# A change to a kernel

A Trainium2 kernel in raw Bass. Each change is traced through the code before it is run; then its result is given, and at the end why.

## The inputs

From the reference program:

~~~python
D_MODEL = 1024
BATCH = 1
SEQ = 256
DEPTH = 1
CHUNK = 64
MIX_WIDTH = D_MODEL
RET_WIDTH = MIX_WIDTH // 2
RWKV_WIDTH = MIX_WIDTH - RET_WIDTH
RET_HEADS = 4
RET_HEAD_DIM = RET_WIDTH // RET_HEADS
RWKV_HEAD_DIM = 64
RWKV_HEADS = RWKV_WIDTH // RWKV_HEAD_DIM
DECAY_LORA = 64
AAA_LORA = 64
GATE_LORA = 128
RWKV_COLS = 3 * RWKV_WIDTH + DECAY_LORA + AAA_LORA + GATE_LORA
IN_COLS = 4 * RET_WIDTH + RWKV_COLS
N_GROUPS = 4
EXPERTS_PER_GROUP = 8
N_EXPERTS = N_GROUPS * EXPERTS_PER_GROUP
TOP_K = 2
D_EXPERT = 512
MOE_BLOCK = 128
ROPE_BASE = 10000.0
NORM_EPS = 1e-6
RET_GN_EPS = 1e-5
RWKV_GN_EPS = 64e-5
HEAD_DIM = 64
MOBA_HEADS = 8
MOBA_WIDTH = MOBA_HEADS * HEAD_DIM
MOBA_BLOCK = 256
MOBA_TOPK = 3
MOBA_Q_CHUNK = 16
DIFF_HEADS = 4
DIFF_QK_DIM = HEAD_DIM
DIFF_V_DIM = 2 * HEAD_DIM
DIFF_WIDTH = DIFF_HEADS * DIFF_V_DIM
MIX_WIDTH_2 = MOBA_WIDTH + DIFF_WIDTH
IN_COLS_2 = sum(IN_SPLITS)
ATTN_Q_BLOCK = 128
ROPE_THETA = 10000.0
EPS = 1e-6
NEG_INF = -1e30
def setup_inputs(seed=0):
    out = dict(first_inputs(seed))
    for name, value in second_inputs(seed + 1).items():
        if name != "x":
            out[name + "_2"] = value
    return out
def setup_inputs(seed=0):
    import zlib
    import numpy as np
    out = dict(_drawn_inputs(seed))
    spreads = {}
    factors = {'ret_gn_gain': 2.711,
     'rwkv_k_k': 4.481,
     'b_route_group': 3.996,
     'attn_norm_2': 4.662,
     'q_norm_moba_2': 8.0,
     'k_norm_moba_2': 8.0,
     'q_norm_diff_2': 8.0,
     'k_norm_diff_2': 8.0,
     'lambda_q1_2': 3.144,
     'lambda_k2_2': 8.0,
     'moba_out_gain_2': 181.793,
     'diff_out_gain_2': 200.0,
     'ffn_norm_2': 174.021}
    for name, (base, spread) in spreads.items():
        noise = np.random.default_rng([zlib.crc32(name.encode()), seed]).standard_normal(out[name].shape)
        drawn = base * np.exp(spread * noise) if base else spread * noise
        out[name] = __import__('jax').numpy.asarray(drawn.astype(out[name].dtype))
    for name, factor in factors.items():
        out[name] = (out[name] * factor).astype(out[name].dtype)
    return out
~~~

## The kernel

This version passes the check below. Parts that the changes do not touch are left out, as marked.

~~~python
from contextlib import ExitStack
import numpy as np
import concourse.bass as bass
from concourse import mybir
F32 = mybir.dt.float32
U32 = mybir.dt.uint32
ALU = mybir.AluOpType
ACT = mybir.ActivationFunctionType
AX = mybir.AxisListType
P = 128
T = 256
TT = T // P
D = 1024
K = D // P
EPS = 1e-6
RET_HEADS, RET_DIM = 4, 128
# ... lines 17 to 21 left out
GROUPS, PER_GROUP = 4, 8
# ... lines 23 to 28 stand in the diff
NEG = -1e30
# ... lines 30 to 40 left out
ROWS1 = {"ret_gain": (0, 512), "rw_gain": (512, 512), "route_bias": (1024, 36)}
# ... lines 42 to 44 left out
N_ROWS2 = 2688
SLOT = 4096
RING = 0
RING_SLOTS = 3
SPARE = RING_SLOTS * SLOT
WORK = 4 * SLOT
MORE = WORK + 16384
KEPT = MORE + 12288
END = 53200
class Order:
    def __init__(self, sem):
        self.sem, self.n = sem, 0
    def step(self, ins):
        ins.then_inc(self.sem, 1)
        self.n += 1
        return ins
    def settle(self, eng):
        eng.wait_ge(self.sem, self.n)
class Banks:
    def __init__(self, kernel, name, banks):
        self.banks = [kernel.psum[b] for b in banks]
        self.filled = kernel.sem(name + "_filled")
        self.emptied = kernel.sem(name + "_emptied")
    def free(self, pe, job):
        if job >= len(self.banks):
            pe.wait_ge(self.emptied, job - len(self.banks) + 1)
        return self.banks[job % len(self.banks)]
    def ready(self, eng, job):
        eng.wait_ge(self.filled, job + 1)
        return self.banks[job % len(self.banks)]
class Kernel:
    def __init__(self, nc, ctx, ins, out):
        self.nc, self.ctx, self.ins, self.out = nc, ctx, ins, out
        self.mem = ctx.enter_context(nc.sbuf_tensor("mem", [P, END], F32))
        self.psum = [ctx.enter_context(nc.psum_tensor(f"bank{i}", [P, 512], F32)) for i in range(8)]
        self.part_sems = []
        self.vec = Order(self.lasting_sem("vector_order"))
        self.place_kept()
        self.landed = [self.lasting_sem(f"slot{i}_landed") for i in range(6)]
        self.x_landed, self.const_landed = self.lasting_sem("x_landed"), self.lasting_sem("const_landed")
        self.loads = [0] * 6
# ... lines 86 to 91 left out
        self.first_half = len(self.chunks)
        self.chunks += [(i["w_in_2"][c], 512) for c in range(6)] + [(i["w_out_2"][c], 512) for c in range(2)]
        self.chunks += [(i["peer_query"][c], 512) for c in range(4)]
    def sem(self, name):
        handle = self.nc.alloc_semaphore(name=name)
        self.part_sems.append(handle)
        return handle
    def lasting_sem(self, name):
        return self.ctx.enter_context(self.nc.semaphore(name))
# ... lines 101 to 113 left out
    def place_kept(self):
        self.cursor = KEPT
        def keep(*shape):
            ap = self.at(self.cursor, *shape)
            self.cursor += int(np.prod(shape))
            return ap
# ... lines 120 to 126 stand in the diff
        self.slot_j = keep(T)
        self.slot_g = keep(T)
        self.lt = keep(4)
    def col(self, name):
        o, n = COLS[name]
        return self.cols[:, o:o + n]
    def slot_of(self, c):
        return c % RING_SLOTS
    def issue(self, sync, upto):
        while self.issued < min(upto, len(self.chunks)):
            c = self.issued
            if c >= RING_SLOTS and not self.first_half <= c < self.first_half + RING_SLOTS:
                sync.wait_ge(*self.used_by[c - RING_SLOTS])
            src, n = self.chunks[c]
            s = self.slot_of(c)
            sync.dma_start(self.at(RING + s * SLOT, K, n), src).then_inc(self.landed[s], 16)
            self.loads[s] += 1
            self.issued += 1
    def plan_chunk(self, c):
        s = self.slot_of(c)
        n = sum(1 for b in range(c + 1) if self.slot_of(b) == s)
        if c >= self.first_half:
            n += EXPERTS // 2
        return s, 16 * n
    def chunk(self, pe, c):
# ... lines 152 to 160 stand in the diff
        turned = Banks(self, name + "_turned", [0, 1, 2, 3])
        order = self.vec
        with nc.Block() as block:
            if first:
                @block.sync
                def _(sync):
                    self.load_first(sync)
            @block.scalar
            def _(act):
                if first:
                    act.wait_ge(self.x_landed, 16)
                for t in range(TT):
                    act.activation(scaled[:, t, :], h[:, t, :], ACT.Square, accum_out=ss[:, t:t + 1]).then_inc(squares, 1)
                act.wait_ge(mean_ready, 1)
                act.activation(root, ms, ACT.Sqrt).then_inc(root_ready, 1)
            @block.vector
            def _(vec):
                vec.wait_ge(squares, TT)
                vec.tensor_scalar(ms, ss, 1.0 / D, EPS, ALU.mult, ALU.add).then_inc(mean_ready, 1)
# ... lines 180 to 182 left out
                for t in range(TT):
                    vec.tensor_scalar(scaled[:, t, :], h[:, t, :], rstd[:, t:t + 1], None, ALU.mult).then_inc(scaled_ready, 1)
# ... lines 185 to 187 left out
                for job in range(2 * TT):
                    t, half = divmod(job, 2)
# ... lines 190 to 194 left out
            def _(pe):
                if first:
                    pe.wait_ge(self.const_landed, 16 * self.n_const)
                for job in range(2 * TT):
                    t, half = divmod(job, 2)
# ... lines 200 to 208 left out
        for dst, src in self.consts:
            sync.dma_start(dst, src).then_inc(self.const_landed, 16)
        self.issue(sync, RING_SLOTS)
    def place_first(self):
        i = self.ins
        at = self.at
# ... lines 215 to 236 left out
        self.rows1 = at(SPARE + 2564, N_ROWS1)
# ... lines 238 to 261 left out
        self.state = at(c + 1746, 4, RW_DIM)
# ... lines 263 to 269 stand in the diff
        self.n_const = len(self.consts)
    def project_first(self):
        nc, xT = self.nc, self.xT
        tokens = Banks(self, "project_tokens", [0, 1, 2, 3])
        features = Banks(self, "project_features", [4, 5, 6, 7])
        raw_used, pad_ready = self.sem("raw_used"), self.sem("raw_pad_ready")
# ... lines 276 to 278 left out
        order = self.vec
# ... lines 280 to 284 left out
        with nc.Block() as block:
            @block.sync
            def _(sync):
                self.issue(sync, 8 + 2)
            @block.tensor
            def _(pe):
                for c in range(4):
                    w = self.chunk(pe, c)
                    for t in range(TT):
# ... lines 294 to 297 left out
                        last.then_inc(tokens.filled, 1)
# ... lines 299 to 350 left out
        nc, ident = self.nc, self.ident
        turned = Banks(self, "ret_turned", [0, 1])
# ... lines 353 to 356 left out
        scores.emptied = p_ready
        v = self.qkvg[:, 2]
        order = self.vec
# ... lines 360 to 448 left out
        order = self.vec
# ... lines 450 to 554 left out
        nc, ident = self.nc, self.ident
        turned = Banks(self, "rwkv_turned", [0, 1, 2, 3])
# ... lines 557 to 561 left out
            def _(pe):
                for job in range(4 * TT):
                    which, t = divmod(job, TT)
                    bank = turned.free(pe, job)
                    for b in range(4):
                        last = pe.transpose(bank[:, b * P:(b + 1) * P], sources[which](b, t), ident)
                    last.then_inc(turned.filled, 1)
            @block.scalar
            def _(act):
                for job in range(4 * TT):
                    which, t = divmod(job, TT)
                    bank = turned.ready(act, job)
                    act.activation(targets[which][:, t], bank[:, :].rearrange("p (h d) -> p h d", h=8),
                                   ACT.Copy).then_inc(turned.emptied, 1)
# ... lines 576 to 584 left out
        scores.emptied = masked
        order = self.vec
# ... lines 587 to 695 left out
            def _(pool):
                for g in range(GROUPS_):
                    pool.wait_ge(masked, 6 * (g + 1))
                    for level in range(LEVELS):
                        pool.tensor_tensor(self.u_n[:, level], self.u_b[:, :, 0:P],
                                           self.mask_level[:, level, :].unsqueeze(1).broadcast_to([P, 4, P]),
                                           ALU.mult).then_inc(level_masks, 1)
# ... lines 703 to 757 left out
        order = self.vec
# ... lines 759 to 780 left out
            def _(act):
                act.wait_ge(var_ready, 1)
                act.activation(self.stat[:, 4, :], self.stat[:, 3, :], ACT.Sqrt).then_inc(root_ready, 1)
# ... lines 784 to 845 left out
    def project_out(self, name, first_chunk, upto):
        nc, h, xT, ident, mixed = self.nc, self.h, self.xT, self.ident, self.mixed
        turned = Banks(self, name + "_turned", [0, 1])
# ... lines 849 to 851 left out
        with nc.Block() as block:
            @block.sync
            def _(sync):
                self.issue(sync, upto)
            @block.tensor
            def _(pe):
                for job in range(2 * TT):
                    t, half = divmod(job, 2)
# ... lines 860 to 863 left out
                    last.then_inc(turned.filled, 1)
                pe.wait_ge(turned.emptied, 2 * TT)
                for c in range(2):
                    w = self.chunk(pe, first_chunk + c)
                    for t in range(TT):
# ... lines 869 to 872 left out
                        last.then_inc(sums.filled, 1)
            @block.scalar
            def _(act):
                for job in range(2 * TT):
                    t, half = divmod(job, 2)
                    bank = turned.ready(act, job)
                    act.activation(xT[:, 4 * half:4 * half + 4, t * P:(t + 1) * P],
                                   bank[:, :].rearrange("p (k t) -> p k t", k=4), ACT.Copy).then_inc(turned.emptied, 1)
            @block.vector
            def _(vec):
                for job in range(2 * TT):
                    c, t = divmod(job, TT)
                    bank = sums.ready(vec, job)
                    part = h[:, t, c * 512:(c + 1) * 512]
# ... lines 887 to 904 stand in the diff
        route_landed = self.sem("route_landed")
        logits_ready, exp_in, exp_out, pair_in, pair_out = (
            self.sem("route_" + n) for n in ("logits", "exp_in", "exp_out", "pair_in", "pair_out"))
# ... lines 908 to 914 stand in the diff
            return s[:, n, 0:TT * width].rearrange("p (t x) -> p t x", t=TT)
        gmax, shifted, gexp, gsum, gprob = tile_view(0, 1), tile_view(1, 4), tile_view(2, 4), tile_view(3, 1), tile_view(4, 1)
        equal, count, chosen, ones = tile_view(5, 4), tile_view(6, 4), tile_view(7, 4), s[:, 8, 0:4]
        product, inside, best = tile_view(9, 32), tile_view(10, 8), tile_view(11, 8)
# ... lines 919 to 930 stand in the diff
                for t in range(TT):
                    for k in range(K):
# ... lines 933 to 965 stand in the diff
                    order.step(vec.tensor_tensor(logits[:, t, :], self.psum[t][:, 0:36], self.rows1[:, o:o + n], ALU.add))
                order.settle(vec)
                order.step(vec.tensor_reduce(gmax, logits[:, :, 0:GROUPS], AX.X, ALU.max))
                order.settle(vec)
                wide = gmax.broadcast_to([P, TT, GROUPS])
                order.step(vec.tensor_tensor(equal, logits[:, :, 0:GROUPS], wide, ALU.is_equal))
                vec.tensor_tensor(shifted, logits[:, :, 0:GROUPS], wide, ALU.subtract).then_inc(exp_in, 1)
# ... lines 973 to 995 left out
                    order.step(vec.max_index(index[:, t], best[:, t], inside[:, t]))
# ... lines 997 to 1002 stand in the diff
                order.step(vec.reciprocal(w0, denom))
# ... lines 1004 to 1008 left out
                for t in range(TT):
                    for n, (pick, w) in enumerate(((pick0, w0), (pick1, w1))):
                        order.step(vec.tensor_scalar(pick[:, t], self.iota8, index_f[:, t, n:n + 1], w[:, t], ALU.is_equal,
                                                     ALU.mult))
                order.settle(vec)
# ... lines 1014 to 1141 stand in the diff
        ss, ms, root, rstd = (self.small[:, i * 2:i * 2 + 2] for i in range(4))
# ... lines 1143 to 1148 stand in the diff
                    act.activation(junk[:, t, :], h[:, t, :], ACT.Square, accum_out=ss[:, t:t + 1]).then_inc(squares, 1)
                act.wait_ge(mean_ready, 1)
                act.activation(root, ms, ACT.Sqrt).then_inc(root_ready, 1)
            @block.vector
            def _(vec):
                vec.wait_ge(squares, TT)
                vec.tensor_scalar(ms, ss, 1.0 / D, EPS, ALU.mult, ALU.add).then_inc(mean_ready, 1)
# ... lines 1156 to 1163 left out
        at = self.at
# ... lines 1165 to 1183 left out
    def project_second(self):
        nc, xT = self.nc, self.xT
        first = self.first_half
# ... lines 1187 to 1191 left out
        order = self.vec
# ... lines 1193 to 1199 left out
            def _(sync):
                self.issue(sync, first + 8)
# ... lines 1202 to 1212 left out
            def _(act):
                act.wait_ge(exp_in, 1)
                act.activation(lam_exp, dots, ACT.Exp).then_inc(exp_out, 1)
                for job in range(6 * TT):
                    bank = tokens.ready(act, job)
                    act.activation(self.qkv2[:, job // TT, job % TT, :], bank[:, :], ACT.Copy).then_inc(tokens.emptied, 1)
                act.wait_ge(mean_ready, 1)
                act.activation(root, ms, ACT.Sqrt).then_inc(root_ready, 1)
# ... lines 1221 to 1272 left out
        nc, ident = self.nc, self.ident
        turned = Banks(self, "attn_turned", [0, 1, 2, 3])
# ... lines 1275 to 1288 left out
        order = self.vec
# ... lines 1290 to 1436 left out
        at = self.at
# ... lines 1438 to 1461 left out
        nc, xT = self.nc, self.xT
        first = self.first_half + 8
# ... lines 1464 to 1470 left out
            def _(sync):
                sync.dma_start(self.sub_keys, self.ins["sub_keys"]).then_inc(keys_landed, 16)
                self.issue(sync, first + 4)
# ... lines 1474 to 1506 left out
        order = self.vec
        exp_in, exp_out, chosen = self.sem("gate_exp_in"), self.sem("gate_exp_out"), self.sem("peer_chosen")
        turned = Banks(self, "slots_turned", [0, 1, 2, 3])
# ... lines 1510 to 1582 left out
            def _(act):
                act.wait_ge(exp_in, TT)
                act.activation(self.gates, self.gates, ACT.Exp).then_inc(exp_out, 1)
                for job in range(3):
                    bank = turned.ready(act, job)
                    dst = (self.slot_i, self.slot_j, self.slot_g)[job]
                    act.activation(dst, bank[:, 0:T], ACT.Copy).then_inc(turned.emptied, 1)
            @block.tensor
            def _(pe):
                pe.wait_ge(chosen, 1)
                for job in range(3):
                    bank = turned.free(pe, job)
                    for t in range(TT):
                        src = self.gates[:, t, :] if job == 2 else self.slot_index[:, job, t, :]
                        last = pe.transpose(bank[:, t * P:(t + 1) * P], src, self.ident)
                    last.then_inc(turned.filled, 1)
    def peer_dense(self):
        nc = self.nc
        BODY, QUAD = 16, 4
        hot_ready, product_done, spread = (self.sem("dense_" + n) for n in ("one_hots", "products", "spread"))
# ... lines 1603 to 1606 left out
            def _(sync):
                for q in range(2):
                    sync.dma_start(self.down_ring[q], self.ins["peer_down"][q]).then_inc(self.down_landed[q], 16)
                    sync.dma_start(self.up_ring[q], self.ins["peer_up"][q]).then_inc(self.up_landed[q], 16)
# ... lines 1611 to 1652 left out
    def peer_experts(self):
        nc, xT = self.nc, self.xT
        acc = [[self.psum[2 * t + n] for n in range(2)] for t in range(TT)]
        hid = [self.psum[4 + n] for n in range(4)]
        hid_ready, gelu_ready, gated_ready, out_done, all_done = (
            self.sem("peer_" + n) for n in ("hidden", "gelu", "gated", "out", "all"))
        zero_again, summed, stored = self.sem("zeros_again"), self.sem("peer_summed"), self.sem("stored")
        pairs = NKEYS // 2
        zeros = self.at(MORE + 11776, 320).bitcast(mybir.dt.bfloat16)
        with nc.Block() as block:
# ... lines 1663 to 1730 left out
            def _(vec):
                vec.memset(zeros, 0.0).then_inc(zero_again, 1)
# ... lines 1733 to 1743 left out
                vec.wait_ge(all_done, 1)
                for t in range(TT):
                    for c in range(2):
                        part = self.h[:, t, c * 512:(c + 1) * 512]
                        vec.tensor_tensor(part, part, acc[t][c][:, :], ALU.add).then_inc(summed, 1)
def build(nc, ins, out):
    with ExitStack() as ctx:
# ... lines 1751 to 1757 left out
        k.rwkv_units()
# ... lines 1759 to 1765 stand in the diff
        k.final_norm()
# ... lines 1767 to 1779 left out
def shape_constants():
# ... lines 1781 to 1795 left out
    half = RET_DIM // 2
# ... lines 1797 to 1808 left out
    ret = np.concatenate([m[:, 0:P, :], m[:, P:T, P:T]], 2).transpose(1, 0, 2).astype(f)
    inv2 = f(1.0) / (f(10000.0) ** (np.arange(0, M_DIM, 2, dtype=f) / f(M_DIM)))
# ... lines 1811 to 1817 stand in the diff
    import numpy as np
# ... lines 1819 to 1822 left out
    def row(v):
# ... lines 1824 to 1858 left out
    ins = {n: nc.dram_tensor(n, v.shape, F32, kind="ExternalInput").ap() for n, v in arrays.items()}
# ... lines 1860 to 1863 left out
~~~

## The check

Each version is built for the chip and then run in the instruction-level simulator with its race detector on. The run must end, and the outputs must be finite and agree with the reference within bounds. A version can fail by a data race, a semaphore race, a deadlock, NaN or inf, wrong values, a read of memory that it has not written, or a refusal by the build. The simulator fills memory that was never written with NaN and refuses most reads of bytes that still belong to an earlier tile.

## Change 1, to the kernel above

~~~diff
--- before.py
+++ after.py
@@ -23,6 +23,8 @@
 EXPERTS = GROUPS * PER_GROUP
 FF = 512
 FT = FF // P
+PAIRS = EXPERTS // 2
+SLOTS_E = 64
 M_HEADS, M_DIM = 8, 64
 F_HEADS, F_DIM = 4, 128
 LAMBDA_INIT = 0.2
@@ -120,7 +122,10 @@
         self.h = keep(TT, D)
         self.xT = keep(K, T)
         self.ident = keep(P)
-        self.iota = keep(P)
+        self.iota_all = keep(2 * P + 1)
+        self.iota = self.iota_all[:, 0:P]
+        self.slot_number = self.iota_all[:, P:P + 1]
+        self.up_to = self.iota_all[:, P + 1:]
         self.cols = keep(N_COLS)
         self.small = keep(64)
         self.slot_i = keep(T)
@@ -152,9 +157,9 @@
         s, value = self.plan_chunk(c)
         pe.wait_ge(self.landed[s], value)
         return self.at(RING + s * SLOT, K, self.chunks[c][1])
-    def rms_to_features(self, name, gain, first=False):
+    def rms_to_features(self, name, gain, first=False, scaled_at=WORK):
         nc, h, xT, ident = self.nc, self.h, self.xT, self.ident
-        scaled = self.at(WORK, TT, D)
+        scaled = self.at(scaled_at, TT, D)
         ss, ms, root, rstd = (self.small[:, i * 2:i * 2 + 2] for i in range(4))
         squares, mean_ready, root_ready, scaled_ready = (
             self.sem(f"{name}_{x}") for x in ("squares", "mean", "root", "scaled"))
@@ -263,7 +268,7 @@
         self.bonus = at(c + 2002, TT, RW_HEADS)
         self.stat = at(c + 2018, 12, 16)
         assert c + 2210 <= END, c + 2210
-        self.consts = [(self.cols, i["cols"]), (self.ident, i["ident"]), (self.iota, i["iota"]),
+        self.consts = [(self.cols, i["cols"]), (self.ident, i["ident"]), (self.iota_all, i["iota"]),
                        (at(c, 1730), i["const1"]), (self.carry, i["carry"]),
                        (self.ret_decay, i["ret_decay"]), (at(MORE + 1024 * 9, 1024), i["lora_up"]),
                        (self.rows1, i["rows1"].partition_broadcast(P))]
@@ -887,18 +892,30 @@
                     vec.tensor_tensor(part, part, bank[:, :], ALU.add).then_inc(sums.emptied, 1)
     def place_experts(self):
         at = self.at
+        self.pick = at(WORK + 8192, TT, PAIRS, P)
+        self.put = at(WORK + 12288, PAIRS, T)
+        self.normed = at(MORE, TT, D)
+        self.gathered = at(MORE + 2048, K, P)
+        self.gate_up = at(MORE + 3072, 2, 512)
+        self.hid = at(MORE + 4096, 2, FT, SLOTS_E)
+        self.slot_out = at(MORE + 4608, D)
+        self.silu_s = at(MORE + 5632, FT, SLOTS_E)
+        self.sum_t = at(MORE + 2048, K, T)
         self.expert_w = at(WORK + 8192, EXPERTS, T)
         self.hidden = at(MORE, 2, FT, T)
         self.silu = at(MORE + 2048, 2, T)
-        o = MORE + 2560
+        self.rows2 = at(MORE + 5900, N_ROWS2)
+        self.const2 = at(MORE + 5900 + N_ROWS2, 256)
+        o = MORE + 5900 + N_ROWS2 + 256
         self.route = at(o, K, 36)
         self.logits = at(o + 288, TT, 36)
-        self.small_moe = at(o + 360, 24, 64)
-        self.weights_t = at(o + 1896, T)
-        self.zeros = at(o + 2152, 320).bitcast(mybir.dt.bfloat16)
-        self.rows2 = at(MORE + 6144, N_ROWS2)
-        self.const2 = at(MORE + 6144 + N_ROWS2, 256)
+        self.small_moe = at(o + 360, 29, 64)
+        self.weights_t = at(o + 2216, 2, T)
+        self.zeros = at(o + 2728, 320).bitcast(mybir.dt.bfloat16)
+        self.ones = at(o + 3048, P)
+        self.over_flag = at(o + 3176, 1)
         self.iota8 = self.iota[:, 0:8]
+        self.weights_left = self.at(o + 3177, TT, EXPERTS)
     def route_tokens(self):
         nc = self.nc
         s = self.small_moe
@@ -908,7 +925,8 @@
         weights_ready, weights_t_ready = self.sem("route_weights"), self.sem("route_weights_t")
         zeros_ready = self.zeros_ready = self.sem("zeros_ready")
         turned_ready = self.sem("route_turned")
-        spread = Banks(self, "spread", [4, 5, 6, 7])
+        spread_w, spread_n = Banks(self, "spread_weights", [4, 5]), Banks(self, "spread_slots", [6, 7])
+        counts_ready, chosen_ready = self.sem("slot_counts"), self.sem("chosen_experts")
         order = self.vec
         logits = self.logits
         def tile_view(n, width):
@@ -919,12 +937,16 @@
         index, index_f = tile_view(12, 8).bitcast(U32), tile_view(13, 8)
         diff, ratio, denom, w0, w1 = (tile_view(14 + n, 1) for n in range(5))
         pick0, pick1 = tile_view(19, 8), tile_view(20, 8)
-        weights = tile_view(21, 32)
+        weights, weights_all = tile_view(21, 32), self.weights_left
+        mask, running, slot, fits = (tile_view(22 + n, 32) for n in range(4))
+        picked, biggest = tile_view(26, 8), s[:, 27, 0:1]
         with nc.Block() as block:
             @block.sync
             def _(sync):
                 sync.dma_start(self.route, self.ins["route"]).then_inc(route_landed, 16)
-                self.load_expert(sync, 0, 0, None)
+                for e in range(2):
+                    for n in range(3):
+                        self.load_weight(sync, 0, e, n)
             @block.tensor
             def _(pe):
                 pe.wait_ge(route_landed, 16)
@@ -933,33 +955,46 @@
                         last = pe.matmul(self.psum[t][:, 0:36], self.xT[:, k, t * P:(t + 1) * P], self.route[:, k, :],
                                          start=(k == 0), stop=(k == K - 1))
                     last.then_inc(logits_ready, 1)
+                pe.wait_ge(chosen_ready, TT)
+                pe.matmul(self.psum[3][:, 0:32], self.up_to, mask[:, 0, :], start=True, stop=True)
+                pe.matmul(self.psum[3][:, 32:64], self.up_to, mask[:, 1, :], start=True, stop=False)
+                pe.matmul(self.psum[3][:, 32:64], self.ones, mask[:, 0, :], start=False, stop=True)
+                pe.matmul(self.psum[3][:, 64:96], self.ones, mask[:, 0, :], start=True, stop=False)
+                pe.matmul(self.psum[3][:, 64:96], self.ones, mask[:, 1, :], start=False,
+                          stop=True).then_inc(counts_ready, 1)
                 pe.wait_ge(weights_ready, TT)
-                for t in range(TT):
-                    last = pe.transpose(self.psum[2][0:EXPERTS, t * P:(t + 1) * P], weights[:, t, :], self.ident)
+                for which, src in enumerate((weights, slot)):
+                    for t in range(TT):
+                        last = pe.transpose(self.psum[2][0:EXPERTS, (which * TT + t) * P:(which * TT + t + 1) * P],
+                                            src[:, t, :], self.ident)
                 last.then_inc(turned_ready, 1)
                 pe.wait_ge(weights_t_ready, 1)
-                for job in range(EXPERTS // 2):
-                    bank = spread.free(pe, job)
-                    for n in range(2):
-                        e = 2 * job + n
-                        last = pe.matmul(bank[:, n * T:(n + 1) * T],
-                                         self.ident[0:EXPERTS, e:e + 1].broadcast_to([EXPERTS, P]),
-                                         self.weights_t[0:EXPERTS, :], start=True, stop=True)
-                    last.then_inc(spread.filled, 1)
+                for job in range(PAIRS // 2):
+                    for which, stage in enumerate((spread_w, spread_n)):
+                        bank = stage.free(pe, job)
+                        for n in range(2):
+                            q = 2 * job + n
+                            for parity in range(2):
+                                e = 2 * q + parity
+                                row = self.ident[0:EXPERTS, e:e + 1].broadcast_to([EXPERTS, 64])
+                                last = pe.matmul(bank[64 * parity:64 * parity + 64, n * T:(n + 1) * T], row,
+                                                 self.weights_t[0:EXPERTS, which, :], start=True, stop=True)
+                        last.then_inc(stage.filled, 1)
             @block.scalar
             def _(act):
                 act.wait_ge(exp_in, 1)
                 act.activation(gexp, shifted, ACT.Exp).then_inc(exp_out, 1)
                 act.wait_ge(pair_in, 1)
                 act.activation(ratio, diff, ACT.Exp).then_inc(pair_out, 1)
-                for job in range(EXPERTS // 2):
-                    bank = spread.ready(act, job)
-                    act.activation(self.expert_w[:, 2 * job:2 * job + 2, :], bank[:, :].rearrange("p (n t) -> p n t", n=2),
-                                   ACT.Copy).then_inc(spread.emptied, 1)
+                for job in range(PAIRS // 2):
+                    bank = spread_w.ready(act, job)
+                    act.activation(self.put[:, 2 * job:2 * job + 2, :], bank[:, :].rearrange("p (n t) -> p n t", n=2),
+                                   ACT.Copy).then_inc(spread_w.emptied, 1)
             @block.vector
             def _(vec):
                 vec.memset(self.zeros, 0.0).then_inc(zeros_ready, 1)
                 order.step(vec.memset(ones, 1.0))
+                order.step(vec.memset(self.ones, 1.0))
                 o, n = ROWS1["route_bias"]
                 for t in range(TT):
                     vec.wait_ge(logits_ready, t + 1)
@@ -997,6 +1032,18 @@
                 vec.tensor_tensor(diff, best[:, :, 1:2], best[:, :, 0:1], ALU.subtract).then_inc(pair_in, 1)
                 order.settle(vec)
                 order.step(vec.tensor_copy(index_f, index))
+                order.settle(vec)
+                for t in range(TT):
+                    for n, pick in enumerate((pick0, picked)):
+                        order.step(vec.tensor_scalar(pick[:, t], self.iota8, index_f[:, t, n:n + 1], None, ALU.is_equal))
+                order.settle(vec)
+                order.step(vec.tensor_tensor(picked, picked, pick0, ALU.add))
+                order.settle(vec)
+                for t in range(TT):
+                    vec.tensor_tensor(mask[:, t].rearrange("p (g e) -> p g e", g=GROUPS),
+                                      picked[:, t].unsqueeze(1).broadcast_to([P, GROUPS, PER_GROUP]),
+                                      chosen[:, t].unsqueeze(2).broadcast_to([P, GROUPS, PER_GROUP]),
+                                      ALU.mult).then_inc(chosen_ready, 1)
                 vec.wait_ge(pair_out, 1)
                 order.step(vec.tensor_scalar(denom, ratio, 1.0, None, ALU.add))
                 order.settle(vec)
@@ -1014,128 +1061,213 @@
                 order.step(vec.tensor_tensor(pick0, pick0, pick1, ALU.add))
                 order.settle(vec)
                 for t in range(TT):
-                    vec.tensor_tensor(weights[:, t].rearrange("p (g e) -> p g e", g=GROUPS),
-                                      pick0[:, t].unsqueeze(1).broadcast_to([P, GROUPS, PER_GROUP]),
-                                      chosen[:, t].unsqueeze(2).broadcast_to([P, GROUPS, PER_GROUP]),
-                                      ALU.mult).then_inc(weights_ready, 1)
+                    order.step(vec.tensor_tensor(weights_all[:, t].rearrange("p (g e) -> p g e", g=GROUPS),
+                                                 pick0[:, t].unsqueeze(1).broadcast_to([P, GROUPS, PER_GROUP]),
+                                                 chosen[:, t].unsqueeze(2).broadcast_to([P, GROUPS, PER_GROUP]), ALU.mult))
+                vec.wait_ge(counts_ready, 1)
+                running_in = self.psum[3][:, 0:64].rearrange("p (t e) -> p t e", t=TT)
+                order.step(vec.tensor_tensor(running, running_in, mask, ALU.mult))
+                order.step(vec.tensor_reduce(biggest, self.psum[3][:, 64:96], AX.X, ALU.max))
+                order.settle(vec)
+                order.step(vec.tensor_scalar(self.over_flag.bitcast(mybir.dt.int32), biggest, float(SLOTS_E), None, ALU.is_gt))
+                order.step(vec.tensor_scalar(fits, running, float(SLOTS_E), None, ALU.is_le))
+                order.step(vec.tensor_scalar(slot, running, -1.0, None, ALU.add))
+                order.settle(vec)
+                vec.tensor_tensor(weights, weights_all, fits, ALU.mult).then_inc(weights_ready, 1)
+                vec.wait_ge(weights_ready, 1)
+                vec.tensor_tensor(weights_all, weights_all, weights, ALU.subtract).then_inc(weights_ready, 1)
+                for t in range(TT):
+                    for q in range(PAIRS):
+                        for n in range(2):
+                            order.step(vec.tensor_scalar(self.pick[:, t, q, n * 64:(n + 1) * 64], self.iota[:, 0:64],
+                                                         slot[:, t, 2 * q + n:2 * q + n + 1], None, ALU.is_equal))
                 vec.wait_ge(turned_ready, 1)
-                vec.tensor_copy(self.weights_t[0:EXPERTS, :], self.psum[2][0:EXPERTS, 0:T]).then_inc(weights_t_ready, 1)
-    def load_expert(self, sync, e, parity, used):
-        for n, name in enumerate(("w_gate", "w_up", "w_down")):
-            s = 3 * parity + n
-            if used is not None and n != 1:
-                sync.wait_ge(*used[n // 2])
-            dst = self.at(RING + s * SLOT, FT, D) if n == 2 else self.at(RING + s * SLOT, K, FF)
-            sync.dma_start(dst, self.ins[name][e]).then_inc(self.landed[s], 16)
-            if isinstance(e, int):
-                self.loads[s] += 1
+                vec.tensor_copy(self.weights_t[0:EXPERTS].rearrange("p a t -> p (a t)"),
+                                self.psum[2][0:EXPERTS, :]).then_inc(weights_t_ready, 1)
+                for job in range(PAIRS // 2):
+                    vec.wait_ge(spread_w.emptied, job + 1)
+                    bank = spread_n.ready(vec, job)
+                    put = self.put[:, 2 * job:2 * job + 2, :].rearrange("p n t -> p (n t)")
+                    vec.scalar_tensor_tensor(out=put, in0=bank[:, :], scalar=self.slot_number, in1=put,
+                                             op0=ALU.is_equal, op1=ALU.mult).then_inc(spread_n.emptied, 1)
+    def load_weight(self, sync, q, parity, n):
+        s = 3 * parity + n
+        dst = self.at(RING + s * SLOT, FT, D) if n == 2 else self.at(RING + s * SLOT, K, FF)
+        src = self.ins[("w_gate", "w_up", "w_down")[n]][q * 2 + parity]
+        sync.dma_start(dst, src).then_inc(self.landed[s], 16)
     def experts(self):
-        nc, xT = self.nc, self.xT
-        acc = [[self.psum[2 * t + n] for n in range(2)] for t in range(TT)]
-        gu = [self.psum[4 + f] for f in range(FT)]
-        base = list(self.loads)
-        for s in range(3):
-            base[s] -= 1
-        gu_ready, silu_ready, gu_used, hidden_ready, down_done = (
-            self.sem("experts_" + n) for n in ("gate_up", "silu", "gate_up_used", "hidden", "down"))
-        all_done = self.sem("experts_all_done")
+        nc, ident = self.nc, self.ident
+        acc = [self.psum[n] for n in range(4)]
+        wide = [self.psum[4], self.psum[5]]
+        gu_bank, turn_bank = self.psum[6], self.psum[7]
+        base = [self.loads[s] for s in range(6)]
+        for s in range(6):
+            self.loads[s] += PAIRS
+        (gather_ready, gather_used, gu_ready, gu_used, turn_ready, silu_ready, hid_ready, down_ready, down_used,
+         scatter_done, all_done, sum_ready) = (self.sem("pair_" + n) for n in (
+            "gathered", "gathered_used", "gate_up", "gate_up_used", "turned", "silu", "hidden", "down", "down_used",
+            "scattered", "all", "sum_copied"))
+        back = Banks(self, "sum_turned", [4, 5])
         rows_landed = self.rows2_landed = self.sem("rows2_landed")
+        gain = self.col("norm2")
         order = self.vec
         def slot(s, *shape):
             return self.at(RING + s * SLOT, *shape)
         with nc.Block() as block:
             @block.sync
             def _(sync):
-                self.load_expert(sync, 1, 1, None)
                 sync.dma_start(self.rows2, self.ins["rows2"].partition_broadcast(P)).then_inc(rows_landed, 16)
                 sync.dma_start(self.const2, self.ins["const2"]).then_inc(rows_landed, 16)
-                with sync.Fori(0, EXPERTS // 2 - 1) as i:
-                    for u in range(2):
-                        e = i * 2 + (2 + u)
-                        self.load_expert(sync, e, u, [(gu_ready, i * 8 + 4 * (u + 1)), (down_done, i * 2 + (u + 1))])
-                for s in range(6):
-                    self.loads[s] = base[s] + EXPERTS // 2
-                sync.wait_ge(down_done, EXPERTS)
-                self.issue(sync, self.first_half + RING_SLOTS)
+                with sync.Fori(1, PAIRS) as q:
+                    sync.wait_ge(gu_ready, q * 2 - 1)
+                    self.load_weight(sync, q, 0, 0)
+                    self.load_weight(sync, q, 0, 1)
+                    sync.wait_ge(gu_ready, q * 2)
+                    self.load_weight(sync, q, 1, 0)
+                    self.load_weight(sync, q, 1, 1)
+                    sync.wait_ge(down_ready, q)
+                    self.load_weight(sync, q, 0, 2)
+                    self.load_weight(sync, q, 1, 2)
             @block.tensor
             def _(pe):
                 pe.wait_ge(self.zeros_ready, 1)
                 def touch(start):
-                    for bank in acc[0] + acc[1]:
+                    for bank in acc:
                         last = pe.matmul(bank[:, :], self.zeros[0:1, 0:P], self.zeros[0:1, P:P + 512], start=start,
                                          stop=not start, skip_group_check=True)
                     return last
-                def gate_up(e, parity, half, used):
+                def one(x, q):
+                    return x[:, q, :] if isinstance(q, int) else x[:, bass.ds(q, 1), :].rearrange("p a x -> p (a x)")
+                def gather(q, first=False):
+                    if not first:
+                        pe.wait_ge(down_used, q * 2 - 2)
+                    for k in range(K):
+                        for t in range(TT):
+                            last = pe.matmul(wide[k // 4][:, (k % 4) * P:(k % 4 + 1) * P],
+                                             self.normed[:, t, k * P:(k + 1) * P], one(self.pick[:, t], q),
+                                             start=(t == 0), stop=(t == TT - 1))
+                    last.then_inc(gather_ready, 1)
+                def gate_up(q, parity):
                     for n in range(2):
-                        s = 3 * parity + n
-                        pe.wait_ge(self.landed[s], half * 16 + 16 * (base[s] + 1))
+                        pe.wait_ge(self.landed[3 * parity + n], (q + 1) * 16 + 16 * base[3 * parity + n])
+                    pe.wait_ge(gather_used, q * 2 + 2)
+                    if not (isinstance(q, int) and q == 0 and parity == 0):
+                        pe.wait_ge(gu_used, q * 2 + parity)
+                    for k in range(K):
+                        for n in range(2):
+                            last = pe.matmul(gu_bank[64 * n:64 * n + 64, :], self.gathered[:, k, 64 * parity:64 * parity + 64],
+                                             slot(3 * parity + n, K, FF)[:, k, :], start=(k == 0), stop=(k == K - 1))
+                    last.then_inc(gu_ready, 1)
+                def turn(q, parity):
+                    pe.wait_ge(gu_used, q * 2 + (parity + 1))
+                    if not (isinstance(q, int) and q == 0 and parity == 0):
+                        pe.wait_ge(hid_ready, q * 2 + parity)
                     for f in range(FT):
-                        if used:
-                            pe.wait_ge(gu_used, e * 4 + (f - 3))
-                        for n in range(2):
-                            w = slot(3 * parity + n, K, FF)
-                            for k in range(K):
-                                last = pe.matmul(gu[f][:, n * T:(n + 1) * T], w[:, k, f * P:(f + 1) * P], xT[:, k, :],
-                                                 start=(k == 0), stop=(k == K - 1))
-                        last.then_inc(gu_ready, 1)
-                def down(e, parity, half):
-                    s = 3 * parity + 2
-                    pe.wait_ge(self.landed[s], half * 16 + 16 * (base[s] + 1))
-                    w = slot(s, FT, D)
-                    for f in range(FT):
-                        pe.wait_ge(hidden_ready, e * 4 + (f + 1))
-                        for t in range(TT):
-                            for n in range(2):
-                                last = pe.matmul(acc[t][n][:, :], self.hidden[:, parity, f, t * P:(t + 1) * P],
-                                                 w[:, f, n * 512:(n + 1) * 512], start=False, stop=False,
-                                                 skip_group_check=True)
-                    last.then_inc(down_done, 1)
+                        last = pe.transpose(turn_bank[:, f * P:(f + 1) * P], self.gate_up[:, parity, f * P:(f + 1) * P], ident)
+                    last.then_inc(turn_ready, 1)
+                def down(q):
+                    for parity in range(2):
+                        pe.wait_ge(self.landed[3 * parity + 2], (q + 1) * 16 + 16 * base[3 * parity + 2])
+                    pe.wait_ge(hid_ready, q * 2 + 2)
+                    pe.wait_ge(gather_used, q * 2 + 2)
+                    for n in range(2):
+                        for f in range(FT):
+                            for parity in range(2):
+                                last = pe.matmul(wide[n][64 * parity:64 * parity + 64, :], self.hid[:, parity, f, :],
+                                                 slot(3 * parity + 2, FT, D)[:, f, n * 512:(n + 1) * 512],
+                                                 start=(f == 0), stop=(f == FT - 1))
+                    last.then_inc(down_ready, 1)
+                def scatter(q):
+                    pe.wait_ge(down_used, q * 2 + 2)
+                    for k in range(K):
+                        last = pe.matmul(acc[k // 2][:, (k % 2) * T:(k % 2 + 1) * T], self.slot_out[:, k * P:(k + 1) * P],
+                                         one(self.put, q), start=False, stop=False, skip_group_check=True)
+                    last.then_inc(scatter_done, 1)
                 touch(True)
-                gate_up(0, 0, 0, False)
-                with pe.Fori(0, EXPERTS // 2 - 1) as i:
-                    gate_up(i * 2 + 1, 1, i, True)
-                    down(i * 2, 0, i)
-                    gate_up(i * 2 + 2, 0, i + 1, True)
-                    down(i * 2 + 1, 1, i)
-                last_pair = EXPERTS // 2 - 1
-                gate_up(EXPERTS - 1, 1, last_pair, True)
-                down(EXPERTS - 2, 0, last_pair)
-                down(EXPERTS - 1, 1, last_pair)
+                gather(0, first=True)
+                gate_up(0, 0)
+                gate_up(0, 1)
+                turn(0, 0)
+                gather(1, first=True)
+                turn(0, 1)
+                with pe.Fori(1, PAIRS - 1) as q:
+                    gate_up(q, 0)
+                    down(q - 1)
+                    gate_up(q, 1)
+                    turn(q, 0)
+                    gather(q + 1)
+                    scatter(q - 1)
+                    turn(q, 1)
+                last_q = PAIRS - 1
+                gate_up(last_q, 0)
+                down(last_q - 1)
+                gate_up(last_q, 1)
+                turn(last_q, 0)
+                scatter(last_q - 1)
+                turn(last_q, 1)
+                down(last_q)
+                scatter(last_q)
                 touch(False).then_inc(all_done, 1)
+                pe.wait_ge(sum_ready, 4)
+                for job in range(2 * TT):
+                    t, half = divmod(job, 2)
+                    bank = back.free(pe, job)
+                    for k in range(4):
+                        last = pe.transpose(bank[:, k * P:(k + 1) * P], self.sum_t[:, 4 * half + k, t * P:(t + 1) * P], ident)
+                    last.then_inc(back.filled, 1)
             @block.scalar
             def _(act):
-                def silus(e, first):
-                    for f in range(FT):
-                        act.wait_ge(gu_ready, e * 4 + (f + 1))
-                        if not (first and f < 2):
-                            act.wait_ge(gu_used, e * 4 + (f - 1))
-                        act.activation(self.silu[:, f % 2, :], gu[f][:, 0:T], ACT.Silu).then_inc(silu_ready, 1)
-                silus(0, True)
-                with act.Fori(1, EXPERTS) as e:
-                    silus(e, False)
+                def copy_gate_up(q, parity):
+                    act.wait_ge(gu_ready, q * 2 + (parity + 1))
+                    act.activation(self.gate_up[:, parity, :], gu_bank[:, :], ACT.Copy).then_inc(gu_used, 1)
+                def silu(q, parity):
+                    act.wait_ge(turn_ready, q * 2 + (parity + 1))
+                    turned = turn_bank[:, :].rearrange("p (f x) -> p f x", f=FT)
+                    act.activation(self.silu_s, turned[:, :, 0:64], ACT.Silu).then_inc(silu_ready, 1)
+                def copy_out(q):
+                    act.wait_ge(down_ready, q + 1)
+                    for n in range(2):
+                        act.activation(self.slot_out[:, n * 512:(n + 1) * 512], wide[n][:, :],
+                                       ACT.Copy).then_inc(down_used, 1)
+                for parity in range(2):
+                    copy_gate_up(0, parity)
+                silu(0, 0)
+                silu(0, 1)
+                with act.Fori(1, PAIRS) as q:
+                    copy_gate_up(q, 0)
+                    copy_out(q - 1)
+                    copy_gate_up(q, 1)
+                    silu(q, 0)
+                    silu(q, 1)
+                copy_out(PAIRS - 1)
+                act.wait_ge(all_done, 1)
+                for n in range(4):
+                    act.activation(self.sum_t[:, 2 * n:2 * n + 2, :], acc[n][:, :].rearrange("p (k t) -> p k t", k=2),
+                                   ACT.Copy).then_inc(sum_ready, 1)
             @block.vector
             def _(vec):
-                def hiddens(e, parity, wait_down):
-                    for f in range(FT):
-                        vec.wait_ge(silu_ready, e * 4 + (f + 1))
-                        if wait_down and f == 0:
-                            vec.wait_ge(down_done, e - 1)
-                        hidden = self.hidden[:, parity, f, :]
-                        vec.tensor_tensor(hidden, self.silu[:, f % 2, :], gu[f][:, T:2 * T], ALU.mult).then_inc(gu_used, 1)
-                        vec.wait_ge(gu_used, e * 4 + (f + 1))
-                        w = self.expert_w[:, e, :] if isinstance(e, int) else \
-                            self.expert_w[:, bass.ds(e, 1), :].rearrange("p a t -> p (a t)")
-                        vec.tensor_tensor(hidden, hidden, w, ALU.mult).then_inc(hidden_ready, 1)
-                hiddens(0, 0, False)
-                hiddens(1, 1, False)
-                with vec.Fori(1, EXPERTS // 2) as i:
-                    hiddens(i * 2, 0, True)
-                    hiddens(i * 2 + 1, 1, True)
-                vec.wait_ge(all_done, 1)
-                for t in range(TT):
+                def copy_gathered(q):
+                    vec.wait_ge(gather_ready, q + 1)
                     for n in range(2):
-                        part = self.h[:, t, n * 512:(n + 1) * 512]
-                        order.step(vec.tensor_tensor(part, part, acc[t][n][:, :], ALU.add))
+                        vec.tensor_tensor(self.gathered[:, 4 * n:4 * n + 4, :], wide[n][:, :].rearrange("p (k s) -> p k s", k=4),
+                                          gain[:, 4 * n:4 * n + 4].unsqueeze(2).broadcast_to([P, 4, P]),
+                                          ALU.mult).then_inc(gather_used, 1)
+                def multiply(q, parity):
+                    vec.wait_ge(silu_ready, q * 2 + (parity + 1))
+                    turned = turn_bank[:, :].rearrange("p (f x) -> p f x", f=FT)
+                    vec.tensor_tensor(self.hid[:, parity], self.silu_s, turned[:, :, 64:P], ALU.mult).then_inc(hid_ready, 1)
+                copy_gathered(0)
+                with vec.Fori(0, PAIRS - 1) as q:
+                    multiply(q, 0)
+                    copy_gathered(q + 1)
+                    multiply(q, 1)
+                multiply(PAIRS - 1, 0)
+                multiply(PAIRS - 1, 1)
+                for job in range(2 * TT):
+                    t, half = divmod(job, 2)
+                    bank = back.ready(vec, job)
+                    part = self.h[:, t, half * 512:(half + 1) * 512]
+                    vec.tensor_tensor(part, part, bank[:, :], ALU.add).then_inc(back.emptied, 1)
     def final_norm(self):
         nc, h = self.nc, self.h
         junk = self.at(WORK, TT, D)
@@ -1143,6 +1275,9 @@
         squares, mean_ready, root_ready = (self.sem(f"final_{x}") for x in ("squares", "mean", "root"))
         order = self.vec
         with nc.Block() as block:
+            @block.sync
+            def _(sync):
+                self.issue(sync, self.first_half + RING_SLOTS)
             @block.scalar
             def _(act):
                 for t in range(TT):
@@ -1759,7 +1894,7 @@
         k.rwkv_scan()
         k.project_out("out1", 8, 10)
         k.end_part()
-        k.rms_to_features("norm2", "norm2")
+        k.rms_to_features("norm2", "norm2", scaled_at=MORE)
         k.place_experts()
         k.route_tokens()
         k.experts()
@@ -1811,7 +1946,7 @@
     ang2 = np.arange(T, dtype=f)[:, None] * inv2[None, :]
     rope2 = np.stack([np.cos(ang2), np.sin(ang2)], 0).reshape(2, TT, P, M_DIM // 2).transpose(2, 0, 1, 3)
     future = np.where(np.arange(P)[None, :] > p[:, None], NEG, 0.0)
-    return {"ident": np.eye(P, dtype=f), "iota": np.broadcast_to(np.arange(P, dtype=f), (P, P)).copy(),
+    return {"ident": np.eye(P, dtype=f), "iota": np.concatenate([np.broadcast_to(np.arange(P), (P, P)), (p % 64)[:, None], s <= t], 1).astype(f),
             "const1": const1, "carry": carry, "ret_decay": np.ascontiguousarray(ret),
             "const2": np.concatenate([rope2.reshape(P, -1), future], 1).astype(f)}
 def laid_out(a):
~~~

### Trace

1. Hunks in order.
- Constants: adds `PAIRS` = 16 and `SLOTS_E` = 64.
- `place_kept`: `iota` becomes part of `iota_all`, 257 columns, with `slot_number` at column 128 and `up_to` at 129 to 256.
- `rms_to_features`: adds `scaled_at`. The `consts` entry now fills `iota_all`.
- `place_experts`: new map with `pick`, `put`, `normed`, `gathered`, `gate_up`, `hid`, `slot_out`, `silu_s`, `sum_t`; moves `rows2`, `const2`, `route` and others; adds `weights_left`.
- `route_tokens`: `spread` splits into banks 4,5 and 6,7; the sync queue now loads two experts; counting matmuls go to bank 3, transposes to bank 2; adds `counts_ready` and `chosen_ready`; vector builds mask, slot, `pick` and `put`.
- `load_expert` becomes `load_weight`. `experts` is rewritten over pairs on banks 0 to 7 with the `pair_*` semaphores.
- `final_norm` gains the sync issue; the `build` call uses `scaled_at=MORE`; the host `iota` array is widened.

2. Space below KEPT. WORK = 16384, MORE = 32768, KEPT = 45056. `pick` holds 2·16·128 = 4096 words at 24576 and ends at 28672; `put` holds 16·256 = 4096 and ends at 32768. From MORE: `normed` to 2048, `gathered` to 3072, `gate_up` to 4096, `hid` to 4608, `slot_out` to 5632, `silu_s` to 5888, `rows2` from 5900 to 8588, `const2` to 8844. Then o = 8844, and `weights_left` ends at o + 3177 + 64 = 12085, under 12288. The six ring slots end at 24576, where `pick` begins. These do not collide.

3. Kept area. `iota_all` adds 129 words. `N_COLS` and the line setting `c` before `assert c + 2210 <= END` are left out, so that total cannot be formed. The lines defining `s` and `t` for `s <= t` are left out too.

4. `scaled_at=MORE`. Does the routed input survive? `scaled` is h·rstd over 32768..34816, the same words as `normed`. The gain is applied later by `copy_gathered` through `gain[:, 4 * n:4 * n + 4]`. The name has its writer, `scaled`, before its first read, and nothing in the new map writes `normed` afterwards.

5. Sync queue of `route_tokens`. Before, `self.load_expert(sync, 0, 0, None)` touched slots 0, 1 and 2 only, and expert 1 was loaded in the following block. Now `for e in range(2): for n in range(3): self.load_weight(sync, 0, e, n)` runs with no wait.
 - e = 0: s = 0, 1, 2, words 0..12288.
 - e = 1: s = 3, 4, 5, words 12288..24576.
 - The s = 3 destination is `self.at(RING + s * SLOT, K, FF)`, 8·512 = 4096 words, 12288..16384.

6. Is anything alive in 12288..24576 during this block? `SPARE = RING_SLOTS * SLOT` = 12288, and `self.rows1 = at(SPARE + 2564, N_ROWS1)` starts at 14852. `ROWS1` puts `route_bias` at 1024 with 36 entries, so it occupies 15876..15912. That lies inside slot 3.

7. Is it read in the same block? The vector queue runs `order.step(vec.tensor_tensor(logits[:, t, :], self.psum[t][:, 0:36], self.rows1[:, o:o + n], ALU.add))` with `o, n = ROWS1["route_bias"]`, for t = 0 and t = 1. Its only printed wait is `vec.wait_ge(logits_ready, t + 1)`.
 That wait leads back to `pe.wait_ge(route_landed, 16)`, which is the route DMA alone. The slot 3 load increments `landed[3]`, which neither logits add waits on, and the sync queue waits for nothing from vector.
 Could the route DMA, issued first on the same queue, order them? It would order the wrong thing, and the Trainium skill's DMA page says two DMAs on one queue are not ordered by issue and only the completion semaphore gives order. No edge runs from the adds to the load in either direction.

8. Does a later line move `rows1`? `place_experts` reassigns `rows2`, not `rows1`, and the read still uses `self.rows1`. So the expert 1 gate DMA writes 15876..15912 while vector may read them: an unordered write and read of the same SBUF bytes, present on every run whatever the timing. If the data lands first, the bias becomes weights and the routing changes.

9. Build legality of the rest of routing. The count matmuls take `up_to` and `ones`, [128,128], with 32-column moving operands. The groups in bank 3 are opened one after another; a later `start=True` clears only bits, and no closed group is added to afterwards, so the data stands. The `put` instruction reads one PSUM tensor, one SBUF tensor and a [P,1] scalar, within the one-PSUM-input rule. The spread writes start at partitions 0 and 64 with 64 rows, which are legal column-tile positions.

10. Landed counts in `experts`. `load_weight` no longer raises `loads`, so `base` is the count before the experts. The wait for q = 0 is 16·(base + 1) and for q = 15 is 16·(base + 16); one load per slot per pair meets both. `self.loads[s] += PAIRS` agrees with `n += EXPERTS // 2` = 16 in `plan_chunk`.

11. Pair pipeline by hand.
 - Before the loop: gather(0) fills banks 4 and 5, and vector raises `gather_used` to 2. gate_up(0,0) and gate_up(0,1) run, the second after `gu_used` 1. turn(0,0) needs `gu_used` 1; turn(0,1) needs `hid_ready` 1.
 - q = 1: gate_up(1,0) needs `gather_used` 4 and `gu_used` 2. down(0) needs `hid_ready` 2 and overwrites banks 4 and 5, already read because gate_up waited for 4. gather(2) needs `down_used` 2, supplied by copy_out(0). scatter(0) needs 2.
 - q = 8: the same shifted, gather(9) needing `down_used` 16.
 - The end: down(15) needs `hid_ready` 32, and scatter(15) needs `down_used` 32 from `copy_out(PAIRS - 1)`. No cycle appears.

12. Reuse in the pair loop. silu(q,1) overwrites `silu_s` only after turn(q,1), which waited for multiply(q,0). `sum_t` overwrites `gathered` and `gate_up` only after `all_done`, behind the last PE reads. These hold.

13. Capacity. `fits` drops assignments past 64 per expert, and `over_flag` is written but no printed line reads it. Wrong values are possible only if an expert exceeds 64 tokens, which the page does not decide.

14. Weighing. The overlap of the slot 3 load with `route_bias` follows from printed constants, has no ordering edge, and comes before the expert loops. It ranks above the uncertain capacity fault and the unseen kept-area total. The forecast is a data race in `route_tokens`.

Verdict before the run: it fails with a data race (chance of passing: 4 in 100).

### Result

The version failed with a data race.

~~~text
RaceCondition: Single-core race (core 0)
READ(mem) without proper synchronization with prior op WRITE(mem) that updates slot3_landed to 16, but this READ only waited on slot3_landed >= 0. The prior op is SDMA packets on HWDGE queue of SP (qSPDynamicHW) engines 0,1,2,3,4,5,6,7,8,9,10,11,12,13,14,15 (#23 on engine 0).
Prior Instruction I-2110 :  SP DMACopy out=[dt.float32@mem_set+12288:[[53200, 128], [1, 4096]]] in=[dt.float32@w_gate_set+524288:[[4096, 128], [1, 4096]]] queue=qSPDynamicHW mode=Copy oob_is_err=True cce_op=AluOpType.bypass single_packet=False ant_dge_precooked=True  update:S[slot3_landed]+=16
Current Instruction I-2248 : DVE TensorTensor wait:S[route_logits]>=1 out=[dt.float32@mem_set+41900:[[53200, 128], [1, 36]]] in=[dt.float32@bank0_set:[[512, 128], [1, 36]], dt.float32@mem_set+15876:[[53200, 128], [1, 36]]] op=AluOpType.add  update:S[vector_order]++1
~~~

## Trying a fix

Step 8 found this fault. I-2110 is the slot 3 load, which writes from word 12288. I-2248 is the vector add that reads `route_bias` at 15876 with only `route_logits` awaited; its `slot3_landed` >= 0 means that no load was awaited.

~~~diff
--- before.py
+++ after.py
@@ -946,4 +946,6 @@
                 sync.dma_start(self.route, self.ins["route"]).then_inc(route_landed, 16)
                 for e in range(2):
+                    if e == 1:
+                        sync.wait_ge(exp_in, 1)
                     for n in range(3):
                         self.load_weight(sync, 0, e, n)
~~~

`exp_in` rises only after `order.settle(vec)` has covered both bias adds, so the slot 3 load now follows both reads. Nothing before `exp_in` needs expert 1, so the wait cannot deadlock, and no landed count changes. The pair loops' waits balance by hand. What remains is a fault hidden until now: an expert with more than 64 tokens, whose excess nothing printed adds back, or a left-out constant such as the `s` and `t` behind `up_to`. Chance of passing: 77 in 100.

The patched version passed the check.

The passing run confirms that the slot 3 load was the fault and the check found no second fault behind it on these inputs; the patched version was not run on a chip. The patch cures it with slightly more order than needed: `exp_in` follows the group maximum and the subtraction too, and the loads into slots 4 and 5 also wait, because the same queue issues them after the slot 3 load, before which the wait stands.

## Why change 1 failed

The deciding rule is in the Trainium skill's DMA page: DMA engines do not wait on semaphores, so any wait has to stand on the issuing queue before the load. Before the change, expert 1 was loaded in the block of `experts`, after the routing block with its bias adds had ended. A chip could take gate weights as the bias, depending on timing (not run).

The trace in hindsight. The forecast was right. Steps 5 to 8 decided it, and their slot, addresses and missing edge hold.

Steps 2 and 10 hold as well: the space sums, and the landed counts, which the patch leaves as they were.

Step 13's overflow doubt stays in the patched version, which still sets `over_flag` without a printed reader and drops assignments past 64. The pass shows only that the outputs stay within bounds on these inputs. Step 3 rested on left-out lines; the build reaching simulation settles its space total.

To carry over. When a load is moved to an earlier block, work out the address range of its destination slot and look for data still read or written in that block in the same words, then for a wait on the issuing queue that orders those accesses before the load.
